# A change to a kernel

A Trainium2 kernel in raw Bass. Each change is traced through the code before it is run; then its result is given, and at the end why.

## The inputs

From the reference program:

~~~python
D_MODEL = 1024
BATCH = 1
SEQ = 512
DEPTH = 2
N_MIXERS = 2
N_LAYERS_A = (DEPTH + 1) // 2
N_LAYERS_B = DEPTH // 2
MEM_LEN = 256
MEM_HEADS = 4
MEM_HEAD_DIM = 64
MEM_WIDTH = MEM_HEADS * MEM_HEAD_DIM
TOK_WIDTH = D_MODEL - MEM_WIDTH
RNN_WIDTH = TOK_WIDTH
RNN_BLOCKS = 8
RNN_BLOCK_DIM = RNN_WIDTH // RNN_BLOCKS
CONV_WIDTH = 4
LRU_C = 8.0
DIFF_HEADS = 6
DIFF_QK_DIM = 64
DIFF_V_DIM = 2 * DIFF_QK_DIM
DIFF_QK_WIDTH = DIFF_HEADS * 2 * DIFF_QK_DIM
DIFF_V_WIDTH = DIFF_HEADS * DIFF_V_DIM
Q_BLOCK = 128
REL_BUCKETS = 32
REL_MAX_EXACT = 16
REL_MAX_DIST = 128
N_GROUPS = 4
EXPERTS_PER_GROUP = 4
N_EXPERTS = N_GROUPS * EXPERTS_PER_GROUP
TOP_K_INNER = 2
D_EXPERT = D_MODEL // 4
IN_A = 2 * RNN_WIDTH + MEM_WIDTH
IN_B = 2 * DIFF_QK_WIDTH + DIFF_V_WIDTH + MEM_WIDTH
EPS = 1e-6
kernel_name = "hybrid_rglru_diffattn_hiermoe"
~~~

The reference program's inputs, by name, type and shape:

~~~text
x: float32 [1, 512, 1024]
mem: float32 [1, 256, 1024]
norm_mix_g: float32 [2, 1024]
w_in_a: float32 [1, 1024, 1792]
w_in_b: float32 [1, 1024, 2560]
w_out: float32 [2, 1024, 1024]
conv_w: float32 [1, 4, 768]
conv_b: float32 [1, 768]
gate_a_w: float32 [1, 8, 96, 96]
gate_a_b: float32 [1, 768]
gate_x_w: float32 [1, 8, 96, 96]
gate_x_b: float32 [1, 768]
lru_lambda: float32 [1, 768]
diff_lq1: float32 [1, 64]
diff_lk1: float32 [1, 64]
diff_lq2: float32 [1, 64]
diff_lk2: float32 [1, 64]
diff_subln_g: float32 [1, 128]
rel_bias: float32 [32, 6]
mem_norm_g: float32 [1024]
w_mem_kv: float32 [2, 1024, 512]
norm_ffn_g: float32 [2, 1024]
w_group: float32 [2, 1024, 4]
w_router: float32 [2, 1024, 16]
w_exp1: float32 [2, 16, 1024, 256]
w_exp3: float32 [2, 16, 1024, 256]
w_exp2: float32 [2, 16, 256, 1024]
final_norm_g: float32 [1024]
~~~

## The kernel

This version passes the check below. Parts that the changes do not touch are left out, as marked.

~~~python
import math
from contextlib import ExitStack
import concourse.bass as bass
from concourse import mybir
F32 = mybir.dt.float32
F16 = mybir.dt.float16
I32 = mybir.dt.int32
ALU = mybir.AluOpType
ACT = mybir.ActivationFunctionType
AXX = mybir.AxisListType.X
P = 128
D = 1024
T = 512
NT = T // P
KC = D // P
MEM = 256
MT = MEM // P
DH = 64
RB, RW = 8, 96
CONV = 4
HEADS = 6
NG, EPG = 4, 4
NE = NG * EPG
DE = 256
EPS = 1e-6
REL = 32
NEAR = 2 * P
REVLEN = 384
UNIT = KC * 256
RING = 6
MORE = 2 * T // P - 1
# ... lines 32 to 50 left out
VEC, NVEC = vec_columns()
def build(nc, x, mem, units, experts, gate_w, vecs, router, diff_l, rel_bias, final_g, onehot, out):
    ctx = ExitStack()
    with ctx:
        def sb(name, shape, dt=F32):
# ... lines 56 to 61 left out
        cat = xs_all[:, :].rearrange("p (c t) -> p c t", t=T)
        hnT = sb("hnT", [P, KC, T])
# ... lines 64 to 68 left out
        wgr = sb("wgr", [P, 2, KC, NG + NE])
# ... lines 70 to 75 left out
        iota = sb("iota", [P, P])
        before = sb("before", [P, P])
        ones = sb("ones", [P, P])
        vec = sb("vec", [P, NVEC])
        small = sb("small", [P, 820])
        def v(name, lo=0, hi=None):
            a, b = VEC[name]
            return vec[:, a + lo:(b if hi is None else a + hi)]
        taken = [0]
        def sm(*shape, dt=None):
            n = 1
            for s in shape:
                n *= s
            a = taken[0]
            taken[0] += n
            assert taken[0] <= 820
            t = small[:, a:a + n]
            if dt is not None:
                t = t.bitcast(dt)
            if len(shape) == 2:
                t = t.rearrange("p (a b) -> p a b", a=shape[0])
            if len(shape) == 3:
                t = t.rearrange("p (a b c) -> p a b c", a=shape[0], b=shape[1])
            return t
        ssq, msq, rstd, mhalf = sm(NT), sm(NT), sm(NT), sm(8)
        mx, nmx, rsum, rec = sm(2, 2), sm(2, 2), sm(2, 2), sm(2, 2)
        lprod, lsum, lexp, neglam = sm(2, DH), sm(2), sm(2), sm(1)
        ossq, orstd, gsub = sm(HEADS), sm(HEADS), sm(1)
        c31 = sm(HEADS)
        iota4, iota16, row16, jcol = sm(4), sm(NE), sm(NE), sm(NE, 3)
        wv1, wv2 = sm(NT), sm(NT)
        r1i, r2i = sm(NT, dt=I32), sm(NT, dt=I32)
        idxi = sm(NE, dt=I32)
        vcount, vsteer = sm(1, dt=I32), sm(1, dt=I32)
        vidx, vc = sm(NE, 3), sm(1)
# ... lines 111 to 124 stand in the diff
        vB = arena[:, 6144:9216].rearrange("p (t c) -> p t c", t=NT)
        bias = memT[:, :, :].rearrange("p k m -> p (k m)")[:, 0:HEADS * NEAR].rearrange("p (h n) -> p h n", h=HEADS)
        hflat = hnT[:, :, :].rearrange("p k t -> p (k t)")
# ... lines 128 to 132 left out
        xgT = [arena[:, (2 + s) * D:(3 + s) * D].rearrange("p (k t) -> p k t", k=KC) for s in range(2)]
# ... lines 134 to 137 left out
        onesl = [arena[:, 7680 + s * 256:7936 + s * 256].bitcast(F16).rearrange("p (c t) -> p c t", c=NT) for s in range(2)]
        rsc = arena[:, 8192:9216]
# ... lines 140 to 171 left out
        def bank(i):
            return ps[:, i, :]
        xs_d = nc.dram_tensor("xs_rows", [T, D], F32).ap()
        y_d = nc.dram_tensor("expert_rows", [(NE + MORE) * P, D], F32).ap()
        rel_d = nc.dram_tensor("bias_rows", [HEADS, P, REVLEN], F32).ap()
        h_in, mem_in, small_in, gate_in, fin_in = (sem(n) for n in ("h_in", "mem_in", "small_in", "gate_in", "fin_in"))
# ... lines 178 to 187 left out
        a_uev, a_gsq, a_T, a_sqrt, a_tg = (sem(n) for n in ("a_uev", "a_gsq", "a_T", "a_sqrt", "a_tg"))
        a_xc, a_q, a_g3, a_cat = (sem(n) for n in ("a_xc", "a_q", "a_g3", "a_cat"))
        a_vec, a_exp = sem("a_vec"), sem("a_exp")
# ... lines 191 to 199 left out
        xs_out, r_lg, r_lgev, r_exp, r_pexp, r_sel, r_rank, r_hot, r_idx, r_idxi, r_done = (
            sem(n) for n in ("xs_out", "r_lg", "r_lgev", "r_exp", "r_pexp", "r_sel", "r_rank", "r_hot", "r_idx", "r_idxi", "r_done"))
        x_full, y_out, c_full = ([sem(f"{n}{s}") for s in range(2)] for n in ("x_full", "y_out", "c_full"))
        x_tr, x_ev, e_up, e_tanh, e_hid, e_ht, e_htev, e_down, e_yev, e_gate = (
            sem(n) for n in ("x_tr", "x_ev", "e_up", "e_tanh", "e_hid", "e_ht", "e_htev", "e_down", "e_yev", "e_gate"))
        sp_turn, pool_turn = sem("sp_turn"), sem("pool_turn")
        v_over, v_done, c_done = sem("v_over"), sem("v_done"), sem("c_done")
# ... lines 207 to 211 left out
        vec_in, pool_zero, zero_out = sem("vec_in"), sem("pool_zero"), sem("zero_out")
# ... lines 213 to 217 left out
        NORM_BASE = [sum(NORM_TILES[:n]) for n in range(6)]
# ... lines 219 to 226 stand in the diff
                    sp.wait_ge(unit_used, n - RING + 1)
                sp.dma_start(ring[:, n % RING, :], units[n, :, :]).then_inc(ring_full[n % RING], 16)
            def load_up(L, e, s, reused=True):
                if reused:
                    sp.wait_ge(e_up, e - 1 + NE * L)
                src = experts[L, e, :, 0:UPW] if isinstance(e, int) else \
                    experts[L, bass.ds(e, 1), :, 0:UPW].rearrange("o p n -> p (o n)")
                sp.dma_start(w_up[s], src).then_inc(up_full[s], 16)
            def load_down(L, e, s, reused=True):
                if reused:
                    sp.wait_ge(e_down, e - 1 + NE * L)
                src = experts[L, e, :, UPW:EXPW] if isinstance(e, int) else \
                    experts[L, bass.ds(e, 1), :, UPW:EXPW].rearrange("o p n -> p (o n)")
                sp.dma_start(w_down[s], src).then_inc(down_full[s], 16)
# ... lines 241 to 249 left out
            for L in range(2):
                for t in range(NT):
                    sp.wait_ge(n_xs, t + 1 + NORM_BASE[2 + 2 * L])
                    sp.dma_start(xs_d[t * P:(t + 1) * P, :], xs[:, t, :]).then_inc(xs_out, 16)
# ... lines 254 to 265 left out
                sp.wait_ge(v_over, 1 + L)
                V = sp.value_load(vcount[0:1, 0:1], min_val=0, max_val=MORE)
                with sp.If(V > 0):
                    sp.sem_inc(v_free[L], 1)
                    with sp.Fori(0, V) as i:
                        sp.wait_ge(v_hot[L], i + 1)
                        sp.sem_inc(sp_turn, 1)
                        ev = sp.value_load(vsteer[0:1, 0:1], min_val=0, max_val=NE - 1)
                        sp.wait_ge(e_down, NE + NE * L)
                        sp.dma_start(w_up[0], experts[L, bass.ds(ev, 1), :, 0:UPW]
                                     .rearrange("o p n -> p (o n)")).then_inc(v_wfull[L], 16)
                        sp.dma_start(w_down[0], experts[L, bass.ds(ev, 1), :, UPW:EXPW]
                                     .rearrange("o p n -> p (o n)")).then_inc(v_wfull[L], 16)
                        sp.wait_ge(v_yev[L], i + 1)
                        sp.dma_start(y_d[bass.ds(i * P + NE * P, P), :], ysb[0]).then_inc(v_out[L], 16)
                        sp.wait_ge(v_out[L], 16 * i + 16)
# ... lines 282 to 288 stand in the diff
            for t in range(NT):
                sp.wait_ge(fin_row, t + 1)
                sp.dma_start(out[t * P:(t + 1) * P, :], xs[:, t, :]).then_inc(fin_out, 16)
            sp.wait_ge(fin_out, 16 * NT)
        @block.gpsimd
        def _(pool):
# ... lines 295 to 302 left out
            pool.iota(iota[:, :], pattern=[[1, P]], base=0, channel_multiplier=0,
                      allow_small_or_imprecise_dtypes=True).then_inc(pool_const, 1)
            pool.iota(tokid[:, :], pattern=[[P, NT]], base=0, channel_multiplier=1,
                      allow_small_or_imprecise_dtypes=True).then_inc(pool_const, 1)
            pool.iota(iota4, pattern=[[1, 4]], base=-16, channel_multiplier=0,
                      allow_small_or_imprecise_dtypes=True).then_inc(pool_const, 1)
            pool.iota(iota16, pattern=[[1, NE]], base=0, channel_multiplier=0,
                      allow_small_or_imprecise_dtypes=True).then_inc(pool_const, 1)
            pool.iota(row16, pattern=[[P, NE]], base=0, channel_multiplier=0,
# ... lines 312 to 324 stand in the diff
                    pool.tensor_tensor(rstd[:, t:t + 1], msq[:, t:t + 1], mhalf[:, 0:1], ALU.pow).then_inc(n_rs, 1)
# ... lines 326 to 332 stand in the diff
                                            ).then_inc(x_full[e % 2], 16)
            def gather_overflow(L):
                pool.wait_ge(v_over, 1 + L)
                V = pool.value_load(vcount[0:1, 0:1], min_val=0, max_val=MORE)
                with pool.If(V > 0):
                    pool.wait_ge(x_tr, NE + NE * L)
                    with pool.Fori(0, V) as i:
                        pool.wait_ge(v_idxi[L], i + 1)
                        pool.sem_inc(pool_turn, 1)
                        pool.indirect_dma_start(xg[0], None, xs_d, bass.IndirectOffsetOnAxis(ap=ovi, axis=0)
                                                ).then_inc(v_xfull[L], 16)
            def gather_results(L):
# ... lines 345 to 348 left out
                for t in range(NT):
                    if t >= 2:
                        pool.wait_ge(c_done, t - 1 + NT * L)
# ... lines 352 to 359 stand in the diff
            gather_results(0)
            powers(3)
            pool.wait_ge(b_in, 16)
            pool.affine_select(out=bias, in_=bias, compare_op=ALU.is_ge, fill=NEG, base=P,
# ... lines 364 to 373 left out
        def _(act):
            links = [0]
            def link(ins):
                links[0] += 1
                ins.then_inc(act_link, 1)
                act.wait_ge(act_link, links[0])
# ... lines 380 to 396 left out
            def b_jobs():
# ... lines 398 to 403 left out
                        yield vB[:, t, c * 256:(c + 1) * 256], slice(0, 256)
# ... lines 405 to 412 stand in the diff
                        act.wait_ge(a_xc, c - 1)
                    act.activation(upad[:, c % 2, 3:515], bank(c % 2)[0:RW, :], ACT.Copy).then_inc(a_uev, 1)
# ... lines 415 to 430 stand in the diff
                    if c >= 1:
                        second(c - 1)
                second(RB - 1)
            def memory_attention(L):
                def softmax(i):
# ... lines 436 to 439 left out
                    for n in range(2):
                        last = act.activation(E[s][:, n, 0:MEM], bank(2 * s + n)[:, 0:MEM], ACT.Exp,
                                              bias=nmx[:, s, n:n + 1], scale=DH ** -0.5, accum_out=rsum[:, s, n:n + 1])
# ... lines 443 to 462 left out
            def diff_attention():
# ... lines 464 to 485 left out
                def block_out(b):
                    for j, (a, n) in enumerate(((0, 4), (4, 2))):
                        act.wait_ge(d_ot, 2 * b + j + 1)
                        act.activation(cat[:, a:a + n, b * P:(b + 1) * P],
                                       bank(6 + j)[:, 0:n * P].rearrange("p (c q) -> p c q", c=n), ACT.Copy,
                                       scale=gsub[:, 0:1]).then_inc(d_otev, 1)
# ... lines 492 to 502 left out
            def routing(L):
                act.wait_ge(r_lg, 1 + L)
                act.wait_ge(zero_out, 16 * MORE)
                act.activation(lg, bank(4)[:, 0:NT * (NG + NE)].rearrange("p (t e) -> p t e", t=NT), ACT.Copy).then_inc(r_lgev, 1)
                act.wait_ge(r_exp, 1 + 2 * L)
                act.activation(rg_e, rg_e, ACT.Exp).then_inc(r_pexp, 1)
                act.wait_ge(r_exp, 2 + 2 * L)
                act.activation(rdiff, rdiff, ACT.Exp).then_inc(r_pexp, 1)
            def experts_act(L):
                def first(e, s):
                    act.wait_ge(e_up, e + 1 + NE * L)
                    act.activation(tnh[s], bank(4 + s)[:, 0:DE], ACT.Tanh, scale=0.5).then_inc(e_tanh, 1)
# ... lines 515 to 518 left out
                def result(e, s, uses):
                    act.wait_ge(e_down, e + 1 + NE * L)
# ... lines 521 to 524 left out
                    if isinstance(e, int):
                        act.dma_start(y_d[e * P:(e + 1) * P, :], ysb[s]).then_inc(y_out[s], 16)
                    else:
                        act.dma_start(y_d[bass.ds(e * P, P), :], ysb[s]).then_inc(y_out[s], 16)
# ... lines 529 to 547 left out
            def overflow(L):
                act.wait_ge(v_over, 1 + L)
                V = act.value_load(vcount[0:1, 0:1], min_val=0, max_val=MORE)
                with act.If(V > 0):
                    act.wait_ge(y_out[0], 16 * NE // 2 + 8 * NE * L)
                    with act.Fori(0, V) as i:
                        act.wait_ge(v_up[L], i + 1)
                        act.activation(tnh[0], bank(4)[:, 0:DE], ACT.Tanh, scale=0.5).then_inc(v_tanh[L], 1)
                        act.wait_ge(v_ht[L], i + 1)
                        act.activation(hidT[0], bank(2)[:, 0:2 * P].rearrange("p (f t) -> p f t", f=2), ACT.Copy
                                       ).then_inc(v_htev[L], 1)
# ... lines 559 to 564 stand in the diff
            kv_jobs()
            recurrence()
# ... lines 567 to 573 left out
            norm_squares(3, lambda t: act.wait_ge(c_done, t + 1), lambda t: xs[:, t, :])
            act.dma_start(lall, diff_l.to_broadcast([P, 4 * DH])).then_inc(b_load, 16)
# ... lines 576 to 578 left out
            act.activation(lexp, lsum, ACT.Exp).then_inc(l_exp, 1)
# ... lines 580 to 590 left out
            act.dma_start(bias, skew).then_inc(b_in, 16)
# ... lines 592 to 598 left out
            act.dma_start(gfin, final_g.to_broadcast([P, D])).then_inc(fin_in, 16)
            norm_squares(5, lambda t: act.wait_ge(c_done, t + 1 + NT), lambda t: xs[:, t, :])
        @block.vector
        def _(dve):
            links = [0]
            def link(ins):
                links[0] += 1
                ins.then_inc(dve_link, 1)
                dve.wait_ge(dve_link, links[0])
            def norm(n, src, turned, g):
                nt = NORM_TILES[n]
                for t in range(nt + 1):
                    if t < nt:
                        dve.wait_ge(n_sq, t + 1 + NORM_BASE[n])
                        dve.tensor_scalar(msq[:, t:t + 1], ssq[:, t:t + 1], 1.0 / D, EPS, ALU.mult, ALU.add
                                          ).then_inc(n_ms, 1)
                        dve.wait_ge(n_rs, t + 1 + NORM_BASE[n])
                        dve.tensor_scalar(xs[:, t, :], src[:, t, :], rstd[:, t:t + 1], None, ALU.mult
                                          ).then_inc(n_xs, 1)
                    if t >= 1:
                        b = 2 * ((t - 1) % 2)
                        dve.wait_ge(n_tr, t + NORM_BASE[n])
# ... lines 621 to 631 stand in the diff
                link(dve.tensor_tensor(z, z, sp, ALU.mult))
                link(dve.tensor_tensor(z2, z, z, ALU.mult))
                link(dve.tensor_scalar(s, z2, 1.0 / 19, None, ALU.mult))
                for k in range(17, 1, -2):
                    link(dve.scalar_tensor_tensor(s, s, 1.0 / k, z2, ALU.add, ALU.mult))
                link(dve.tensor_scalar(s, s, 1.0, 4.0, ALU.add, ALU.mult))
# ... lines 638 to 643 stand in the diff
                def conv(c):
                    u, o = upad[:, c % 2, :], xc[c % 2]
                    w = v("conv_w", c * CONV, (c + 1) * CONV)[0:RW, :]
                    dve.wait_ge(a_uev, c + 1)
                    if c >= 2:
                        dve.wait_ge(a_gates, c - 1)
                        dve.wait_ge(a_cat, c - 1)
                    link(dve.tensor_scalar(o, u[:, 0:T], w[:, 0:1], v("conv_b", c, c + 1)[0:RW, :], ALU.mult, ALU.add))
                    for j in range(1, CONV):
                        ins = dve.scalar_tensor_tensor(o, u[:, j:j + T], w[:, j:j + 1], o, ALU.mult, ALU.add)
# ... lines 654 to 682 stand in the diff
                    if i < n:
# ... lines 684 to 687 left out
                    if i >= 1:
                        s = (i - 1) % 2
                        dve.wait_ge(m_exp, i + MS * L)
                        link(dve.reciprocal(rec[:, s, :], rsum[:, s, :]))
                        dve.tensor_tensor(E[s][:, :, 0:MEM], E[s][:, :, 0:MEM],
                                          rec[:, s, :].unsqueeze(2).to_broadcast([P, 2, MEM]), ALU.mult).then_inc(m_p, 1)
# ... lines 694 to 698 left out
            def routing(L):
                def bc(a, axis, shape):
                    return a.unsqueeze(axis).to_broadcast(shape)
# ... lines 702 to 710 left out
                dve.tensor_tensor(rg_e, g, bc(r_gmax, 2, [P, NT, NG]), ALU.subtract).then_inc(r_exp, 1)
# ... lines 712 to 741 left out
                link(dve.scalar_tensor_tensor(rk, r_rankv, 1.0, sel, ALU.add, ALU.mult))
                link(dve.tensor_scalar(rk, rk, -1.0, None, ALU.add))
                def hot(e):
                    if e >= 2:
                        dve.wait_ge(r_idx, e - 1 + NE * L)
                    dve.tensor_tensor(onesl[e % 2], bc(iota[:, :], 1, [P, NT, P]), bc(rk[:, :, e], 2, [P, NT, P]), ALU.is_equal
                                      ).then_inc(r_hot, 1)
                hot(0)
# ... lines 750 to 759 stand in the diff
                flat = r_over.rearrange("p e j -> p (e j)")
# ... lines 761 to 769 left out
                link(dve.tensor_tensor(r_slot, r_slot, bc(r_base, 1, [P, NT, NE]), ALU.mult))
# ... lines 771 to 785 left out
            def experts_dve(L):
# ... lines 787 to 799 left out
                hidden_of(0, 0, False)
# ... lines 801 to 807 stand in the diff
                    rows(2 * i + 2, 0)
                hidden_of(NE - 2, 0)
                rows(NE - 1, 1)
                hidden_of(NE - 1, 1)
            def overflow(L):
                dve.wait_ge(v_over, 1 + L)
                V = dve.value_load(vcount[0:1, 0:1], min_val=0, max_val=MORE)
                steps = 12
                with dve.If(V > 0):
                    with dve.Fori(0, V) as i:
# ... lines 818 to 834 left out
                        dve.tensor_tensor(onesl[0], iota[:, :].unsqueeze(1).to_broadcast([P, NT, P]),
                                          v_rk.unsqueeze(2).to_broadcast([P, NT, P]), ALU.is_equal).then_inc(v_hot[L], 1)
# ... lines 837 to 844 left out
            def combine(L):
                for t in range(NT):
                    dve.wait_ge(c_full[t % 2], 32 * (t // 2 + 1) + 32 * (NT // 2) * L)
                    link(dve.scalar_tensor_tensor(h[:, t, :], comb[t % 2][0], wv1[:, t:t + 1], h[:, t, :], ALU.mult, ALU.add))
                    dve.scalar_tensor_tensor(h[:, t, :], comb[t % 2][1], wv2[:, t:t + 1], h[:, t, :], ALU.mult, ALU.add
                                             ).then_inc(c_done, 1)
            def lambda_and_bias():
# ... lines 852 to 855 left out
                dve.tensor_copy(relrep, relsb.unsqueeze(2).to_broadcast([REL, HEADS, P])).then_inc(b_rep, 1)
# ... lines 857 to 860 left out
            def diff_attention():
                def scores(i):
                    b, hd = STEPS[i]
                    s, nk = i % 2, (b + 1) * P
                    near = min(nk, NEAR)
                    far = nk - near
                    S = ps[:, 2 * s:2 * s + 2, :]
                    dve.wait_ge(d_s, i + 1)
                    if i >= 2:
                        dve.wait_ge(d_pt, i - 1)
                    last = dve.scalar_tensor_tensor(E[s][:, :, far:nk], S[:, :, far:nk], DH ** -0.5,
                                                    bias[:, hd, NEAR - near:NEAR].unsqueeze(1).to_broadcast([P, 2, near]),
                                                    ALU.mult, ALU.add)
                    if far:
                        last = dve.tensor_scalar(E[s][:, :, 0:far], S[:, :, 0:far], DH ** -0.5, c31[:, hd:hd + 1],
                                                 ALU.mult, ALU.add)
                    link(last)
                    link(dve.tensor_reduce(mx[:, s, :], E[s][:, :, 0:nk], AXX, ALU.max))
                    dve.tensor_scalar(nmx[:, s, :], mx[:, s, :], -1.0, None, ALU.mult).then_inc(d_nmx, 1)
                def weights(i):
# ... lines 881 to 883 left out
                    link(dve.reciprocal(rec[:, s, :], rsum[:, s, :]))
# ... lines 885 to 888 left out
                def subnorm(b):
# ... lines 890 to 894 left out
                    dve.tensor_scalar(ossq, ossq, 1.0 / P, EPS, ALU.mult, ALU.add).then_inc(d_ms, 1)
# ... lines 896 to 901 stand in the diff
                        scores(i)
                    if i >= 1:
                        weights(i - 1)
                    if i % HEADS == 2 and i > HEADS:
# ... lines 906 to 916 stand in the diff
            norm(2, h, hnT, "ffn0")
# ... lines 918 to 921 left out
            norm(3, h, hnT, "mix1")
# ... lines 923 to 926 left out
            norm(4, h, hnT, "ffn1")
# ... lines 928 to 939 left out
        def _(pe):
# ... lines 941 to 944 left out
            def chain(dst, pairs):
                pairs = list(pairs)
                for k, (lhsT, rhs) in enumerate(pairs):
                    ins = mm(dst, lhsT, rhs, start=(k == 0), stop=(k == len(pairs) - 1))
                return ins
# ... lines 950 to 981 left out
            def recurrence():
                def project(c):
                    for j, (done, b) in enumerate(((a_ux, 0), (a_ug, 2))):
                        n = INA + 2 * (c // 2) + j
                        w = unit(n)[:, 0:KC * 2 * RW].rearrange("p (k n) -> p k n", k=KC)
                        if c >= 2:
                            pe.wait_ge((a_uev, a_cat)[j], c - 1)
# ... lines 989 to 994 left out
                def gates(c):
# ... lines 996 to 998 left out
                    else:
                        pe.wait_ge(gate_in, 16)
                    mm(bank(4)[0:RW, :], gw[:, 0, c, :], xc[c % 2], start=True, stop=True)
                    mm(bank(5)[0:RW, :], gw[:, 1, c, :], xc[c % 2], start=True, stop=True).then_inc(a_gates, 1)
# ... lines 1003 to 1012 left out
            def memory_attention(L):
                def scores(i):
                    t, hp = MSTEPS[i]
                    if i >= 2:
                        pe.wait_ge(m_exp, i - 1 + MS * L)
                    for n in range(2):
                        r = slice(n * DH, (n + 1) * DH)
                        ins = mm(bank(2 * (i % 2) + n)[:, 0:MEM], qmT[r, hp, t * P:(t + 1) * P], kTm[r, hp, :],
                                 start=True, stop=True)
                    ins.then_inc(m_s, 1)
# ... lines 1023 to 1032 left out
                def values(i):
# ... lines 1034 to 1038 left out
                    for n in range(2):
                        hd = 2 * hp + n
                        ins = chain(bank(6 + s)[n * DH:(n + 1) * DH, 0:P],
# ... lines 1042 to 1044 left out
                pe.wait_ge(job_ev, jobs[0])
                if L == 0:
# ... lines 1047 to 1055 stand in the diff
                        values(i - 2)
            def output(L):
                pe.wait_ge(m_oev, MS + MS * L)
                pe.wait_ge(a_cat, RB)
                if L == 1:
                    pe.wait_ge(d_otev, 2 * NT)
                n0, chunks = ((OUTA, [RW] * RB + [P] * 2), (OUTB, [P] * 8))[L]
                for j, rows in enumerate(chunks):
                    w = unit(n0 + j // 2)[0:rows, (j % 2) * D:(j % 2 + 1) * D]
                    last = j == len(chunks) - 1
                    for t in range(NT):
                        for b in range(2):
                            ins = mm(bank(2 * t + b), cat[0:rows, j, t * P:(t + 1) * P], w[:, b * 512:(b + 1) * 512],
# ... lines 1069 to 1071 left out
                    if j % 2 == 1 and not last:
                        ins.then_inc(unit_used, 1)
# ... lines 1074 to 1079 stand in the diff
                                ((hnT[:, k, t * P:(t + 1) * P], wgr[:, L, k, :]) for k in range(KC)))
                ins.then_inc(r_lg, 1)
                if L == 0:
                    kv(KV1)
# ... lines 1084 to 1092 stand in the diff
                return ins
            def up_tile(s):
                w = w_up[s].rearrange("p (k n) -> p k n", k=KC)
                return chain(bank(4 + s), ((xgT[s][:, k, :], w[:, k, :]) for k in range(KC)))
# ... lines 1097 to 1100 left out
            def down_tile(s):
                w = w_down[s].rearrange("p (f n) -> p f n", f=2)
                for b in range(2):
                    ins = chain(bank(6 + b), ((hidT[s][:, f, :], w[:, f, b * 512:(b + 1) * 512]) for f in range(2)))
                return ins
            def experts_pe(L):
# ... lines 1107 to 1117 left out
                def down(e, s, use, reused=True):
# ... lines 1119 to 1122 left out
                    down_tile(s).then_inc(e_down, 1)
# ... lines 1124 to 1133 left out
                turn(2, 0, 2)
                down(0, 0, 1, False)
# ... lines 1136 to 1141 stand in the diff
                    up(2 * i + 1, 1, i + 1)
                    turn(2 * i + 2, 0, i + 2)
                    down(2 * i, 0, i + 1)
                    turn_h(2 * i + 1, 1)
                h8 = NE // 2
                up(NE - 2, 0, h8)
                turn(NE - 1, 1, h8)
                down(NE - 3, 1, h8 - 1)
# ... lines 1150 to 1154 left out
            def overflow(L):
                pe.wait_ge(v_over, 1 + L)
                V = pe.value_load(vcount[0:1, 0:1], min_val=0, max_val=MORE)
                with pe.If(V > 0):
                    with pe.Fori(0, V) as i:
                        pe.wait_ge(v_hot[L], i + 1)
                        chain(bank(3)[:, 0:1], ((onesl[0][:, c, :], tokid[:, c:c + 1]) for c in range(NT))).then_inc(v_idx[L], 1)
# ... lines 1162 to 1197 left out
            def diff_attention():
                def scores(i):
                    b, hd = STEPS[i]
                    s, nk = i % 2, (b + 1) * P
                    if i >= 2:
                        pe.wait_ge(d_nmx, i - 1)
                    for n in range(2):
                        r = slice(n * DH, (n + 1) * DH)
                        ins = mm(bank(2 * s + n)[:, 0:nk], qT[r, hd, b * P:(b + 1) * P], kT[r, hd, 0:nk], start=True, stop=True)
                    ins.then_inc(d_s, 1)
# ... lines 1208 to 1216 left out
                def values(i):
# ... lines 1218 to 1221 left out
                    chain(bank(5)[:, 0:P], ((PTs[i % 2][:, c, :], vB[:, c, hd * P:(hd + 1) * P]) for c in range(b + 1))
                          ).then_inc(d_o, 1)
                def turn_out(b):
# ... lines 1225 to 1227 left out
                    for j, (a, n) in enumerate(((0, 4), (4, 2))):
                        for c in range(n):
                            ins = nc.tensor.transpose(bank(6 + j)[:, c * P:(c + 1) * P], On[:, a + c, :], ident[:, :])
# ... lines 1231 to 1239 stand in the diff
                        values(i - 2)
# ... lines 1241 to 1268 left out
def reversed_buckets(np):
# ... lines 1270 to 1272 left out
    hot = np.zeros((REL, REVLEN), np.float32)
    hot[bucket, np.arange(REVLEN)] = 1.0
    return hot
def kernel(**inputs):
# ... lines 1277 to 1285 left out
    for L, n in ((0, KV0), (1, KV1)):
# ... lines 1287 to 1306 left out
    experts = np.empty((2, NE, P, EXPW), np.float32)
    up = np.concatenate([a["w_exp1"], a["w_exp3"]], axis=3).reshape(2, NE, KC, P, 2 * DE)
    experts[..., :UPW] = up.transpose(0, 1, 3, 2, 4).reshape(2, NE, P, UPW)
    experts[..., UPW:] = a["w_exp2"].reshape(2, NE, 2, P, D).transpose(0, 1, 3, 2, 4).reshape(2, NE, P, 2 * D)
    vecs = np.zeros((P, NVEC), np.float32)
    def vec(name, block):
        lo, hi = VEC[name]
        vecs[:block.shape[0], lo:hi] = block
    for name, g in (("mix0", a["norm_mix_g"][0]), ("mix1", a["norm_mix_g"][1]), ("ffn0", a["norm_ffn_g"][0]),
                    ("ffn1", a["norm_ffn_g"][1]), ("mem", a["mem_norm_g"])):
        vec(name, g.reshape(KC, P).T)
    vec("subln", a["diff_subln_g"][0].reshape(P, 1))
# ... lines 1319 to 1326 stand in the diff
        "router": router, "diff_l": diff_l, "rel_bias": a["rel_bias"], "final_g": a["final_norm_g"].reshape(1, D),
        "onehot": reversed_buckets(np),
    }
    arrays = {f"in_{k}": np.ascontiguousarray(w) for k, w in arrays.items()}
    nc = bacc.Bacc("TRN2", target_bir_lowering=False, num_devices=1)
    args = [nc.dram_tensor(k, w.shape, mybir.dt.from_np(w.dtype), kind="ExternalInput").ap() for k, w in arrays.items()]
# ... lines 1333 to 1335 left out
    return r.results[0]["out_0"].reshape(1, T, D)
~~~

## The check

Each version is built for the chip and then run in the instruction-level simulator with its race detector on. The run must end, and the outputs must be finite and agree with the reference within bounds. A version can fail by a data race, a semaphore race, a deadlock, NaN or inf, wrong values, a read of memory that it has not written, or a refusal by the build. The simulator fills memory that was never written with NaN and refuses most reads of bytes that still belong to an earlier tile.

## Change 1, to the kernel above

~~~diff
--- before.py
+++ after.py
@@ -111,14 +111,16 @@
         rk = sm(NT, NE)
         ntot = sm(NE)
         ovi = sm(1, dt=I32)
-        hba, hbx, spl, sp8 = sm(RB), sm(RB), sm(RB), sm(RB)
+        hba, hbx, spl, msp = sm(RB), sm(RB), sm(RB), sm(RB)
         tokid = sb("tokid", [P, NT], F16)
         upad = arena[0:RW, 0:2 * 515].rearrange("p (s n) -> p s n", s=2)
         def ab(i, n=1):
             a = 1040 + 512 * i
             return arena[0:RW, a:a + 512 * n]
         xc = [ab(0), ab(1)]
-        ta, tx, sq, dd, ra, hh, gg, gq = (ab(i) for i in range(2, 10))
+        ta, tx0, sq, dd, ra0, ra1, gg, gq = (ab(i) for i in range(2, 10))
+        ra = [ra0, ra1]
+        tx = [tx0, cat[0:RW, RB + 1, :]]
         gw = arena[0:RW, 1040 + 5120:1040 + 5120 + 2 * RB * RW].rearrange("p (s g j) -> p s g j", s=2, g=RB)
         qT = arena[:, 0:3072].rearrange("p (c t) -> p c t", c=HEADS)
         kT = arena[:, 3072:6144].rearrange("p (c t) -> p c t", c=HEADS)
@@ -219,8 +221,8 @@
         block = ctx.enter_context(nc.Block())
         @block.sync
         def _(sp):
+            sp.dma_start(vec[:, :], vecs).then_inc(vec_in, 16)
             sp.dma_start(xs[:, 0:MT, :], mem.rearrange("(t p) d -> p t d", p=P)).then_inc(mem_in, 16)
-            sp.dma_start(vec[:, :], vecs).then_inc(vec_in, 16)
             sp.dma_start(h[:, :, :], x.rearrange("(t p) d -> p t d", p=P)).then_inc(h_in, 16)
             def load_unit(n):
                 if n >= RING:
@@ -282,7 +284,7 @@
                         sp.sem_inc(v_free[L], 1)
                 sp.sem_inc(v_done, 1)
                 if L == 0:
-                    sp.wait_ge(e_down, NE)
+                    sp.wait_ge(c_done, 3)
                     first_experts(1)
                     for n in range(INB + RING - 2, UNITS):
                         load_unit(n)
@@ -312,13 +314,9 @@
                       allow_small_or_imprecise_dtypes=True).then_inc(pool_const, 1)
             pool.iota(jcol, pattern=[[0, NE], [P, 3]], base=P, channel_multiplier=0,
                       allow_small_or_imprecise_dtypes=True).then_inc(pool_const, 1)
-            pool.dma_start(gw, gate_w.rearrange("s p n -> p s n").rearrange("p s (g j) -> p s g j", g=RB)).then_inc(gate_in, 16)
-            pool.dma_start(wgr[:, :, :, :], router.rearrange("l p k e -> p l k e")).then_inc(small_in, 16)
+            pool.dma_start(gw, gate_w.rearrange("p (s g j) -> p s g j", s=2, g=RB)).then_inc(gate_in, 16)
+            pool.dma_start(wgr[:, :, :, :], router.rearrange("p (l k e) -> p l k e", l=2, k=KC)).then_inc(small_in, 16)
             pool.dma_start(c31, rel_bias[REL - 1:REL, :].to_broadcast([P, HEADS])).then_inc(small_in, 16)
-            pool.memset(rsc, 0.0).then_inc(pool_zero, 1)
-            pool.wait_ge(pool_zero, 1)
-            for j in range(MORE):
-                pool.dma_start(y_d[(NE + j) * P:(NE + j + 1) * P, :], rsc).then_inc(zero_out, 16)
             def powers(n):
                 for t in range(NORM_TILES[n]):
                     pool.wait_ge(n_ms, t + 1 + NORM_BASE[n])
@@ -326,7 +324,7 @@
             def gather_experts(L):
                 pool.wait_ge(xs_out, 16 * NT + 16 * NT * L)
                 for e in range(NE):
-                    pool.wait_ge(r_idxi, (1 if e < 2 else 2) + 2 * L)
+                    pool.wait_ge(r_idxi, e // 2 + 1 + NE // 2 * L)
                     if e >= 2:
                         pool.wait_ge(x_tr, e - 1 + NE * L)
                     pool.indirect_dma_start(xg[e % 2], None, xs_d, bass.IndirectOffsetOnAxis(ap=idxi[:, e:e + 1], axis=0)
@@ -352,8 +350,14 @@
                     for r, ri in enumerate((r1i, r2i)):
                         pool.indirect_dma_start(comb[t % 2][r], None, y_d, bass.IndirectOffsetOnAxis(ap=ri[:, t:t + 1], axis=0)
                                                 ).then_inc(c_full[t % 2], 16)
+            def zero_rows():
+                pool.memset(rsc, 0.0).then_inc(pool_zero, 1)
+                pool.wait_ge(pool_zero, 1)
+                for j in range(MORE):
+                    pool.dma_start(y_d[(NE + j) * P:(NE + j + 1) * P, :], rsc).then_inc(zero_out, 16)
             powers(0)
             powers(1)
+            zero_rows()
             powers(2)
             gather_experts(0)
             gather_overflow(0)
@@ -405,8 +409,6 @@
                 for c in range(2):
                     yield qmT[:, c, :], slice(0, T)
             def recurrence():
-                act.wait_ge(a_vec, 1)
-                act.activation(spl[0:RW, :], spl[0:RW, :], ACT.Exp, scale=-1.0).then_inc(a_exp, 1)
                 def first(c):
                     act.wait_ge(a_ux, c + 1)
                     if c >= 2:
@@ -415,16 +417,21 @@
                 def second(c):
                     act.wait_ge(a_gates, c + 1)
                     if c >= 1:
-                        act.wait_ge(a_cat, c)
+                        act.wait_ge(a_q, c)
+                    if c >= 2:
+                        act.wait_ge(a_cat, c - 1)
                     link(act.activation(ta, bank(4)[0:RW, :], ACT.Tanh, bias=hba[0:RW, c:c + 1], scale=0.5))
-                    act.activation(tx, bank(5)[0:RW, :], ACT.Tanh, bias=hbx[0:RW, c:c + 1], scale=0.5)
+                    act.activation(tx[c % 2], bank(5)[0:RW, :], ACT.Tanh, bias=hbx[0:RW, c:c + 1], scale=0.5)
+                    act.activation(ra[c % 2], ta, ACT.Exp, bias=msp[0:RW, c:c + 1], scale=msp[0:RW, c:c + 1])
                     act.activation(ta, ta, ACT.Tanh, bias=spl[0:RW, c:c + 1], scale=spl[0:RW, c:c + 1]).then_inc(a_T, 1)
                     act.wait_ge(a_ug, c + 1)
+                    if c >= 1:
+                        act.wait_ge(a_tg, c)
                     act.activation(gq, bank(2 + c % 2)[0:RW, :], ACT.Square).then_inc(a_gsq, 1)
                     act.wait_ge(a_g3, c + 1)
                     act.activation(gg, gq, ACT.Tanh, scale=GELU_C).then_inc(a_tg, 1)
                     act.wait_ge(a_q, c + 1)
-                    act.activation(sq, dd, ACT.Sqrt, scale=-1.0).then_inc(a_sqrt, 1)
+                    act.activation(sq, dd, ACT.Sqrt).then_inc(a_sqrt, 1)
                 act.wait_ge(a_vec, 2)
                 for c in range(RB):
                     first(c)
@@ -559,6 +566,8 @@
                         act.wait_ge(v_down[L], i + 1)
                         act.activation(ysb[0].rearrange("p (b n) -> p b n", b=2), ps[:, 6:8, :], ACT.Copy
                                        ).then_inc(v_yev[L], 1)
+            act.wait_ge(a_vec, 1)
+            act.activation(spl[0:RW, :], spl[0:RW, :], ACT.Exp, scale=-1.0).then_inc(a_exp, 1)
             norm_squares(0, lambda t: act.wait_ge(mem_in, 16), lambda t: hflat[:, t * D:(t + 1) * D])
             act.wait_ge(h_in, 16)
             norm_squares(1, lambda t: act.wait_ge(n_tr, MT), lambda t: xs[:, t, :])
@@ -621,11 +630,13 @@
                         dve.tensor_tensor(turned[:, :, (t - 1) * P:t * P],
                                           ps[:, b:b + 2, :].rearrange("p b (k t) -> p (b k) t", k=KC // 2),
                                           v(g).unsqueeze(2).to_broadcast([P, KC, P]), ALU.mult).then_inc(n_ev, 1)
+            def absolute_lambda():
+                lam, z = v("lam")[0:RW, :], hbx[0:RW, :]
+                link(dve.tensor_scalar(z, lam, -1.0, None, ALU.mult))
+                dve.tensor_tensor(spl[0:RW, :], lam, z, ALU.max).then_inc(a_vec, 1)
             def channel_vectors():
-                lam, s, z, z2 = v("lam")[0:RW, :], hba[0:RW, :], hbx[0:RW, :], sp8[0:RW, :]
+                lam, s, z, z2 = v("lam")[0:RW, :], hba[0:RW, :], hbx[0:RW, :], msp[0:RW, :]
                 sp = spl[0:RW, :]
-                link(dve.tensor_scalar(z, lam, -1.0, None, ALU.mult))
-                dve.tensor_tensor(sp, lam, z, ALU.max).then_inc(a_vec, 1)
                 dve.wait_ge(a_exp, 1)
                 link(dve.tensor_scalar(z, sp, 2.0, None, ALU.add))
                 link(dve.reciprocal(z, z))
@@ -638,6 +649,8 @@
                 link(dve.tensor_tensor(s, s, z, ALU.mult))
                 link(dve.tensor_scalar(z, lam, -1.0, 0.0, ALU.mult, ALU.max))
                 link(dve.scalar_tensor_tensor(sp, z, 2.0, s, ALU.mult, ALU.add))
+                link(dve.tensor_scalar(sp, sp, 2.0, None, ALU.mult))
+                dve.tensor_scalar(msp[0:RW, :], sp, -1.0, None, ALU.mult)
                 link(dve.tensor_scalar(hba[0:RW, :], v("gate_a_b")[0:RW, :], 0.5, None, ALU.mult))
                 dve.tensor_scalar(hbx[0:RW, :], v("gate_x_b")[0:RW, :], 0.5, None, ALU.mult).then_inc(a_vec, 1)
             def recurrence():
@@ -654,29 +667,33 @@
                         if j < CONV - 1:
                             link(ins)
                     ins.then_inc(a_xc, 1)
-                def mix(c):
+                def decay(c):
                     ug = bank(2 + c % 2)[0:RW, :]
                     dve.wait_ge(a_T, c + 1)
+                    if c >= 1:
+                        dve.wait_ge(a_sqrt, c)
+                    link(dve.tensor_tensor(dd, ra[c % 2], ra[c % 2], ALU.mult))
+                    dve.scalar_tensor_tensor(dd, dd, 1.0, ta, ALU.add, ALU.mult).then_inc(a_q, 1)
                     dve.wait_ge(a_gsq, c + 1)
                     link(dve.tensor_scalar(gq, gq, 0.044715, 1.0, ALU.mult, ALU.add))
                     dve.tensor_tensor(gq, gq, ug, ALU.mult).then_inc(a_g3, 1)
-                    link(dve.tensor_scalar(ra, ta, 1.0, None, ALU.add))
-                    link(dve.reciprocal(ra, ra))
-                    link(dve.scalar_tensor_tensor(dd, ta, 2.0, ra, ALU.mult, ALU.mult))
-                    link(dve.tensor_scalar(ra, dd, -1.0, 1.0, ALU.mult, ALU.add))
-                    dve.scalar_tensor_tensor(dd, dd, -2.0, dd, ALU.add, ALU.mult).then_inc(a_q, 1)
-                    dve.scalar_tensor_tensor(tx, tx, 1.0, xc[c % 2], ALU.add, ALU.mult)
+                    link(dve.scalar_tensor_tensor(tx[c % 2], tx[c % 2], 1.0, xc[c % 2], ALU.add, ALU.mult))
+                def scan(c):
+                    ug = bank(2 + c % 2)[0:RW, :]
+                    b = tx[c % 2]
                     dve.wait_ge(a_tg, c + 1)
-                    link(dve.scalar_tensor_tensor(gg, gg, 1.0, ug, ALU.add, ALU.mult))
+                    dve.scalar_tensor_tensor(gg, gg, 1.0, ug, ALU.add, ALU.mult)
                     dve.wait_ge(a_sqrt, c + 1)
-                    link(dve.scalar_tensor_tensor(tx, tx, 0.5, sq, ALU.mult, ALU.mult))
-                    link(dve.tensor_tensor_scan(hh, ra, tx, 0.0, ALU.mult, ALU.add))
-                    dve.scalar_tensor_tensor(cat[0:RW, c, :], hh, 0.5, gg, ALU.mult, ALU.mult).then_inc(a_cat, 1)
-                for c in range(RB):
-                    conv(c)
-                    if c >= 1:
-                        mix(c - 1)
-                mix(RB - 1)
+                    link(dve.scalar_tensor_tensor(b, b, 0.5, sq, ALU.mult, ALU.mult))
+                    link(dve.tensor_tensor_scan(sq, ra[c % 2], b, 0.0, ALU.mult, ALU.add))
+                    dve.scalar_tensor_tensor(cat[0:RW, c, :], sq, 0.5, gg, ALU.mult, ALU.mult).then_inc(a_cat, 1)
+                for c in range(RB + 2):
+                    if c >= 2:
+                        scan(c - 2)
+                    if c < RB:
+                        conv(c)
+                    if 1 <= c <= RB:
+                        decay(c - 1)
             def memory_attention(L):
                 n = len(MSTEPS)
                 for i in range(n + 1):
@@ -750,10 +767,20 @@
                 hot(1)
                 dve.wait_ge(r_idx, 2 + NE * L)
                 dve.tensor_copy(idxi[:, 0:2], bank(3)[:, 0:2]).then_inc(r_idxi, 1)
-                for e in range(2, NE):
-                    hot(e)
-                dve.wait_ge(r_idx, NE + NE * L)
-                dve.tensor_copy(idxi[:, 2:NE], bank(3)[:, 2:NE]).then_inc(r_idxi, 1)
+                hot(2)
+                hot(3)
+                dve.wait_ge(r_idx, 4 + NE * L)
+                dve.tensor_copy(idxi[:, 2:4], bank(3)[:, 2:4]).then_inc(r_idxi, 1)
+            def hot_pair(L, e):
+                for s in range(2):
+                    dve.wait_ge(r_idx, e + s - 1 + NE * L)
+                    dve.tensor_tensor(onesl[s], iota[:, :].unsqueeze(1).to_broadcast([P, NT, P]),
+                                      rk[:, :, bass.ds(e + s, 1)].to_broadcast([P, NT, P]), ALU.is_equal).then_inc(r_hot, 1)
+                dve.wait_ge(r_idx, e + 2 + NE * L)
+                dve.tensor_copy(idxi[:, bass.ds(e, 2)], bank(3)[:, 0:2]).then_inc(r_idxi, 1)
+            def slots(L):
+                def bc(a, axis, shape):
+                    return a.unsqueeze(axis).to_broadcast(shape)
                 for j in range(1, NT):
                     last = dve.tensor_scalar(r_over[:, :, j - 1], ntot, float(j * P), None, ALU.is_gt)
                 link(last)
@@ -801,7 +828,9 @@
                 rows(1, 1, False)
                 hidden_of(1, 1, False)
                 rows(2, 0)
+                slots(L)
                 with dve.Fori(1, NE // 2 - 1) as i:
+                    hot_pair(L, 2 * i + 2)
                     hidden_of(2 * i, 0)
                     rows(2 * i + 1, 1)
                     hidden_of(2 * i + 1, 1)
@@ -896,6 +925,7 @@
                     dve.wait_ge(d_rs, b + 1)
                     dve.tensor_tensor(On, Osb, orstd.unsqueeze(2).to_broadcast([P, HEADS, P]), ALU.mult).then_inc(d_on, 1)
                 n = len(STEPS)
+                dve.wait_ge(small_in, 32)
                 dve.wait_ge(b_mask, 1)
                 for i in range(n + 1):
                     if i < n:
@@ -906,11 +936,11 @@
                         subnorm(i // HEADS - 1)
                 subnorm(NT - 1)
             dve.wait_ge(vec_in, 16)
-            dve.wait_ge(small_in, 32)
             dve.memset(upad[:, :, 0:3], 0.0).then_inc(dve_const, 1)
+            absolute_lambda()
             norm(0, xs, memT, "mem")
+            norm(1, h, hnT, "mix0")
             channel_vectors()
-            norm(1, h, hnT, "mix0")
             recurrence()
             memory_attention(0)
             output(0)
@@ -1047,9 +1077,10 @@
                     pe.wait_ge(a_cat, RB)
                 else:
                     pe.wait_ge(d_otev, 2 * NT)
+                scores(0)
                 for i in range(n + 2):
-                    if i < n:
-                        scores(i)
+                    if i + 1 < n:
+                        scores(i + 1)
                     if 1 <= i <= n:
                         turn(i - 1)
                     if i >= 2:
@@ -1074,6 +1105,8 @@
                 pe.wait_ge(o_mm, NT + NT * L)
                 pe.sem_inc(unit_used, 1)
             def routing(L):
+                if L == 0:
+                    pe.wait_ge(small_in, 32)
                 pe.wait_ge(n_ev, NT + NORM_BASE[2 + 2 * L])
                 for t in range(NT):
                     ins = chain(bank(4)[:, t * (NG + NE):(t + 1) * (NG + NE)],
@@ -1084,9 +1117,12 @@
                 pe.wait_ge(r_sel, 1 + L)
                 mm(bank(5)[:, 0:64], before[:, :], sel.rearrange("p t e -> p (t e)"), start=True, stop=True)
                 mm(bank(5)[:, 64:128], ones[:, :], sel.rearrange("p t e -> p (t e)"), start=True, stop=True).then_inc(r_rank, 1)
-                for e in range(NE):
-                    pe.wait_ge(r_hot, e + 1 + NE * L)
-                    chain(bank(3)[:, e:e + 1], ((onesl[e % 2][:, c, :], tokid[:, c:c + 1]) for c in range(NT))).then_inc(r_idx, 1)
+                for e in range(4):
+                    slot_tokens(L, e, e % 2, e)
+            def slot_tokens(L, e, s, column):
+                pe.wait_ge(r_hot, e + 1 + NE * L)
+                chain(bank(3)[:, column:column + 1], ((onesl[s][:, c, :], tokid[:, c:c + 1]) for c in range(NT))
+                      ).then_inc(r_idx, 1)
             def turn_tile(s):
                 for k in range(KC):
                     ins = nc.tensor.transpose(ps[:, k // 4, (k % 4) * P:(k % 4 + 1) * P], xg[s][:, k * P:(k + 1) * P], ident[:, :])
@@ -1136,6 +1172,9 @@
                 turn_h(1, 1)
                 with pe.Fori(1, NE // 2 - 1) as i:
                     up(2 * i, 0, i + 1)
+                    pe.wait_ge(r_idxi, i + 1 + (NE // 2) * L)
+                    slot_tokens(L, 2 * i + 2, 0, 0)
+                    slot_tokens(L, 2 * i + 3, 1, 1)
                     turn(2 * i + 1, 1, i + 1)
                     down(2 * i - 1, 1, i)
                     turn_h(2 * i, 0)
@@ -1231,9 +1270,10 @@
                         ins.then_inc(d_ot, 1)
                 n = len(STEPS)
                 pe.wait_ge(job_ev, jobs[0])
+                scores(0)
                 for i in range(n + 2):
-                    if i < n:
-                        scores(i)
+                    if i + 1 < n:
+                        scores(i + 1)
                     if 1 <= i <= n:
                         turn(i - 1)
                     if i >= 2:
@@ -1319,8 +1359,8 @@
     vec("conv_w", a["conv_w"][0].reshape(CONV, RB, RW).transpose(2, 1, 0).reshape(RW, RB * CONV))
     for name, key in (("conv_b", "conv_b"), ("gate_a_b", "gate_a_b"), ("gate_x_b", "gate_x_b"), ("lam", "lru_lambda")):
         vec(name, a[key][0].reshape(RB, RW).T)
-    router = np.concatenate([a["w_group"], a["w_router"]], axis=2).reshape(2, KC, P, NG + NE).transpose(0, 2, 1, 3)
-    gate_w = np.stack([a["gate_a_w"][0], a["gate_x_w"][0]]).transpose(0, 2, 1, 3).reshape(2, RW, RB * RW)
+    router = np.concatenate([a["w_group"], a["w_router"]], axis=2).reshape(2, KC, P, NG + NE).transpose(2, 0, 1, 3).reshape(P, -1)
+    gate_w = np.stack([a["gate_a_w"][0], a["gate_x_w"][0]]).transpose(2, 0, 1, 3).reshape(RW, 2 * RB * RW)
     diff_l = np.concatenate([a[k][0] for k in ("diff_lq1", "diff_lk1", "diff_lq2", "diff_lk2")]).reshape(1, -1)
     arrays = {
         "x": a["x"][0], "mem": a["mem"][0], "units": units, "experts": experts, "gate_w": gate_w, "vecs": vecs,
~~~

### Trace

1. The diff, in order.
- Names: `sp8` becomes `msp`; `hh` becomes `ra1`; `tx[1]` is `cat[0:RW, 9, :]`.
- SP: `vecs` loads first; `e_down, NE` becomes `c_done, 3`.
- Pool: flat `gate_w` and `router` views; `rsc` zeroing moves after `powers(1)`; `r_idxi` thresholds become pairwise.
- ACT: the Exp of `spl` moves first; `second` gains an Exp into `ra` and new waits; Sqrt loses its -1 scale.
- DVE: `absolute_lambda`; `spl` doubled, `msp` negated; `mix` splits into `decay` and `scan`; `hot_pair` and `slots`; `small_in` wait moved.
- PE: both attentions issue scores one step ahead; `small_in` wait in routing; `slot_tokens` inside the expert loop, bank 3.
- Host: two transposes.

2. Host layouts. Router becomes [P, 2, KC, 20], matched by `"p (l k e) -> p l k e", l=2, k=KC`. `gate_w` becomes [96, 2, 8, 96], matched by `s=2, g=RB`. Both agree with the tiles.

3. Vectors. `absolute_lambda` raises `a_vec` to 1 after `vec_in`. ACT waits for 1, applies Exp in place and raises `a_exp`. `channel_vectors` waits on that, and its last instruction makes `a_vec` 2. ACT's squares follow the Exp, which needs only the DVE's first two instructions, so no cycle forms. Is `msp` safe as `z2`? Its last scratch read precedes several links. Its final write is followed by a linked instruction before `a_vec` 2.

4. Mathematics. The old decay was (1-T)/(1+T) = exp(-2·s·(t+1)) with s = old `spl`. The new `ra` is exp(-2s·(t+1)), the same. The new T is tanh(y) with y = 2s(t+1), and (a²+1)·tanh(y) = 1-a². Sqrt without scale is right, and `dd` is not negative.

5. Recurrence buffers. DVE trip c runs `scan(c-2)`, `conv(c)`, `decay(c-1)`.
- `ta`: ACT at c waits `a_q` ≥ c, which follows `decay(c-1)`'s read.
- `tx[c%2]`, `ra[c%2]`: the last reader is `scan(c-2)`; `a_cat` ≥ c-1 covers it.
- `gg`: is it overwritten while `scan(c-1)` reads it? ACT writes it after `a_g3` ≥ c+1, from `decay(c)`, queued on DVE after `scan(c-1)` with links in between. Closed.
- `sq`, now also the scan result: ACT writes after `a_q` ≥ c+1, likewise after `scan(c-1)`.
- `dd`: `dve.wait_ge(a_sqrt, c)`.
- `gq`: ACT's previous Tanh read is covered by `a_tg` ≥ c.
- ug bank 2+c%2: project(c) waits `a_cat` c-1, which follows the last read in `scan(c-2)`.

6. Recurrence progress. Trip 0 is conv(0). Trip 1 is conv(1), decay(0), needing `a_T` 1 from second(0), which ACT runs after first(1). Trip 2 is scan(0), needing `a_tg` 1 and `a_sqrt` 1, both from second(0) once decay(0) ran; then conv(2) finds `a_cat` 1. Trip 8 is scan(6), decay(7); trip 9 is scan(7). `a_cat` ends at 8 = RB. No cycle, on the assumption that PE interleaves project and gates; those lines are left out.

7. `tx[1]` in `cat` chunk 9 covers elements 4608 to 5119. xs covers at most 4096 of the shared tensor, so pending turns do not touch it. Memory attention output lands there only after PE's `a_cat, RB` wait at L = 0.

8. `rsc` is arena 8192 to 9216; `gw` ends at 6160+1536 = 7696, and `upad` and the `ab` slots lie lower. ACT's `zero_out` wait before `lg` still stands, and DVE's routing follows `r_lgev`. Before routing the printed lines show no other user.

9. `small_in`: `wgr` is first read in PE routing, now behind a wait for 32; `c31` in diff attention, behind the DVE wait. Both DMAs total 32.

10. Token slots. Routing does 0 to 3: `r_hot` 4, `r_idx` 4, `r_idxi` 2. Loop i = 1..6 gives e = 4, 6, ..., 14.
- i = 1: DVE waits `r_idx` 3 and 4, writes both `onesl`. PE waits `r_idxi` 2, then `r_hot` 5 and 6, and fills bank 3 columns 0 and 1. DVE waits `r_idx` 6, copies to `idxi[4:6]`, `r_idxi` 3.
- i = 4: e = 10; DVE waits 9, 10 and 12; PE waits `r_idxi` 5; the copy makes 6.
- i = 6: e = 14; the copy makes `r_idxi` 8 = NE//2. Layer 1 starts at offset 8, and `r_hot`, `r_idx` at 16.
Pool's threshold e//2+1 is 3 for e = 4 and 8 for e = 15, as produced.

11. Is there a cycle in the loop? DVE's pair at i = 1 needs PE past `up(2)`, which needs `rows(2, 0)`, issued before the loop. PE's `turn(4)` needs gather 4, which needs `r_idxi` 3, whose slot products precede that turn. `turn_h(2i-1)` of the previous trip needs `hidden_of(2i-1)`, already issued. No cycle.

12. Does bank 3 or `onesl` collide with expert work? Turns use banks 0 and 1, up 4 and 5, down 6 and 7. Overflow evacuates a hidden turn from bank 2. If the turn for s = 1 used bank 3, ACT's evacuation could meet `slot_tokens`, a bank conflict. The lines of `turn_h` are left out, so this is open; bank 2 alone would fit the printed ones. `onesl` at 7680 to 8192 is above xgT, which ends at 4096; buffers between are left out.

13. `slots(L)` runs before the loop and supplies `v_over` and `r_done`. Their printed waiters come after experts. `rk` is needed afterwards by `hot_pair`; whether the left-out slot lines change it cannot be read.

14. Scores one ahead. Memory: scores(i+1) waits `m_exp` i, and the softmax of step i-1 needs at most turn(i-3), already issued. Diff: scores(i+1) waits `d_nmx` i; DVE step i-1 waits `d_pt` i-2, PE turns through i-3. `subnorm(0)` at DVE trip 8 needs values(5), in PE trip 7. Progress holds.

15. SP's `c_done, 3` comes after `sp_done`-side work (correctly, `v_done`). Combine 0 to 2 imply all expert results were written, so `e_down` reached 16. Nothing printed in the combine needs the loads held back.

16. No printed line fails. The riskiest access is the bank 3 write inside the expert loop, closed against its own reader by `pe.wait_ge(r_idxi, i + 1 + (NE // 2) * L)`; its neighbour in the hidden turns remains unseen. The forecast is a pass, with a bank conflict the main alternative.

Verdict before the run: it passes the check (chance of passing: 70 in 100).

### Result

The version passed the check.

## Why change 1 passed

A near version deadlocked:

~~~text
DeadlockException: Deadlock detected!
simulate(): machine quiescent with 5 timeline(s) still parked — deadlock:
  Core 0: PE waits for PL, PL waits for DVE, DVE waits for PE.
  The program has branches, so an instruction said to be still to come may never run.
  Core 0: PE is stuck at I-4050 (EventSemaphore, just before kernel.py:1120): x_full0 (Sem186) is 32 and must be >= 48. PL I-452 (DMACopy, kernel.py:329) would add 16, but comes 2 instructions after I-449, where PL is stuck; 13 more instructions would add to it.
[cut]
~~~

From that version to this one (the hunks that bear on the fault; 16 others are left out):

~~~diff
--- before.py
+++ after.py
@@ -826,9 +831,9 @@
                 slots(L)
                 with dve.Fori(1, NE // 2 - 1) as i:
+                    hot_pair(L, 2 * i + 2)
                     hidden_of(2 * i, 0)
                     rows(2 * i + 1, 1)
                     hidden_of(2 * i + 1, 1)
                     rows(2 * i + 2, 0)
-                    hot_pair(L, 2 * i + 2)
                 hidden_of(NE - 2, 0)
                 rows(NE - 1, 1)
@@ -1165,4 +1173,7 @@
                 with pe.Fori(1, NE // 2 - 1) as i:
                     up(2 * i, 0, i + 1)
+                    pe.wait_ge(r_idxi, i + 1 + (NE // 2) * L)
+                    slot_tokens(L, 2 * i + 2, 0, 0)
+                    slot_tokens(L, 2 * i + 3, 1, 1)
                     turn(2 * i + 1, 1, i + 1)
                     down(2 * i - 1, 1, i)
@@ -1172,7 +1183,4 @@
                     down(2 * i, 0, i + 1)
                     turn_h(2 * i + 1, 1)
-                    pe.wait_ge(r_idxi, i + 1 + (NE // 2) * L)
-                    slot_tokens(L, 2 * i + 2, 0, 0)
-                    slot_tokens(L, 2 * i + 3, 1, 1)
                 h8 = NE // 2
                 up(NE - 2, 0, h8)
~~~

The token slots for experts 4 to 15 are now computed inside the expert loop, so the order within a trip decides. PE's `turn(2 * i + 2, 0, i + 2)` turns rows whose gather waits for `r_idxi`. At i = 1 that is expert 4: Pool needs `r_idxi` at 3, and routing left it at 2. The third increment comes from `hot_pair(L, 4)`, which itself needs PE's `slot_tokens` for 4 and 5. Here `hot_pair(L, 2 * i + 2)` opens the DVE trip and both `slot_tokens` calls stand before `turn(2 * i + 1, 1, i + 1)`, so gather 4 is released before the turn that needs it.

The near version had both at the end of the trip. Its message shows `x_full0` at 32 and needing 48: gathers 0 and 2 had arrived, and gather 4, the third on slot 0, had not. Pool waits for DVE, likely at the `r_idxi` wait. DVE waits for PE, likely in `rows(2 * i + 2, 0)`, whose body is left out. PE sits in front of its own `slot_tokens`. The other lines that differ have no part in this circle. The rule comes from the code and the message: a producer may not be queued behind the consumer of its result on the same in-order queue.

On a chip. No chip run of this version is shown, and a pass in the simulator leaves that open.

The trace in hindsight. The forecast was right. Steps 10 and 11 decided it: the counts 3 at i = 1, 6 at i = 4 and 8 at i = 6 recount, and step 11's "whose slot products precede that turn" is the order that the near version lacked. Step 3 is false in "needs only the DVE's first two instructions": `dve.memset(upad[:, :, 0:3], 0.0)` comes first, so the Exp needs three; the conclusion stands. Step 16 ranked bank 3 as the riskiest access, while the near failure was the loop order. Steps 6, 12, 13 and parts of 7 and 14 rested on left-out lines. The pass settles, for the simulator, the doubts about bank 3 against the hidden turns, about `rk` after `slots`, and about the interleaving of project and gates.

To carry over. When index computation moves into the loop that consumes it, take the first trip and check on every engine that the instructions producing the next index stand before the one that waits for data fetched with it.
